# A change to a kernel

A Trainium2 kernel in raw Bass. Each change is traced through the code before it is run; then its result is given, and at the end why.

## The inputs

From the reference program:

~~~python
D_MODEL = 1024
BATCH = 1
SEQ = 512
DEPTH = 2
GRID_W = 64
CTX_LEN = 256
Q_BLOCK = 128
ROPE_BASE = 10000.0
LN_EPS = 1e-6
RMS_EPS = 1e-6
SUBLN_EPS = 1e-5
DA_HEADS = D_MODEL // 256
DA_DIM = 64
DA_VDIM = 2 * DA_DIM
MLA_HEADS = D_MODEL // 256
MLA_Q_RANK = D_MODEL // 4
MLA_KV_RANK = D_MODEL // 8
MLA_NOPE = 64
MLA_ROPE = 32
MLA_VDIM = 64
NA_HEADS = D_MODEL // 256
NA_DIM = 64
NA_KH = 8
NA_KW = 16
D_FF = 4 * D_MODEL
MIX_WIDTH = DA_HEADS * DA_VDIM + MLA_HEADS * MLA_VDIM + NA_HEADS * NA_DIM
IN_SIZES = (DA_HEADS * 2 * DA_DIM, DA_HEADS * 2 * DA_DIM, DA_HEADS * DA_VDIM,
            MLA_Q_RANK, MLA_KV_RANK, MLA_ROPE,
            NA_HEADS * NA_DIM, NA_HEADS * NA_DIM, NA_HEADS * NA_DIM)
IN_WIDTH = sum(IN_SIZES)
DN_ALPHA = (2.0 * DEPTH) ** 0.25
DN_BETA = (8.0 * DEPTH) ** -0.25
kernel_name = 'hybrid_parallel_head_dit_block'
_drawn_inputs = setup_inputs
def setup_inputs(seed: int = 0) -> dict:
    key = jax.random.key(seed)
    ks = jax.random.split(key, 24)
    def nrm(k, shape, s):
        return jax.random.normal(k, shape, jnp.float32) * s
    nl = DEPTH
    return {
        'x': nrm(ks[0], (BATCH, SEQ, D_MODEL), 1.0),
        'c': nrm(ks[1], (BATCH, D_MODEL), 1.0),
        'ctx': nrm(ks[2], (BATCH, CTX_LEN, D_MODEL), 1.0),
        'c_ctx': nrm(ks[3], (D_MODEL,), 1.0),
        'w_mod': nrm(ks[4], (nl, D_MODEL, 6 * D_MODEL), 0.5 * D_MODEL ** -0.5),
        'b_mod': nrm(ks[5], (nl, 6 * D_MODEL), 0.01),
        'w_in': nrm(ks[6], (nl, D_MODEL, IN_WIDTH), D_MODEL ** -0.5),
        'da_lam_q1': nrm(ks[7], (nl, DA_DIM), 0.1),
        'da_lam_k1': nrm(ks[8], (nl, DA_DIM), 0.1),
        'da_lam_q2': nrm(ks[9], (nl, DA_DIM), 0.1),
        'da_lam_k2': nrm(ks[10], (nl, DA_DIM), 0.1),
        'da_subln_g': 1.0 + nrm(ks[11], (nl, DA_VDIM), 0.01),
        'mla_q_norm_g': 1.0 + nrm(ks[12], (nl, MLA_Q_RANK), 0.01),
        'mla_w_uq': nrm(ks[13], (nl, MLA_Q_RANK, MLA_HEADS * (MLA_NOPE + MLA_ROPE)), MLA_Q_RANK ** -0.5),
        'mla_kv_norm_g': 1.0 + nrm(ks[14], (nl, MLA_KV_RANK), 0.01),
        'mla_w_ukv': nrm(ks[15], (nl, MLA_KV_RANK, MLA_HEADS * (MLA_NOPE + MLA_VDIM)), MLA_KV_RANK ** -0.5),
        'na_rpb': nrm(ks[16], (nl, NA_HEADS, 2 * NA_KH - 1, 2 * NA_KW - 1), 0.05),
        'w_out': nrm(ks[17], (nl, MIX_WIDTH, D_MODEL), DN_BETA * MIX_WIDTH ** -0.5),
        'ln1_g': 1.0 + nrm(ks[18], (nl, D_MODEL), 0.01),
        'ln1_b': nrm(ks[19], (nl, D_MODEL), 0.01),
        'w_ff1': nrm(ks[20], (nl, D_MODEL, D_FF), D_MODEL ** -0.5),
        'w_ff2': nrm(ks[21], (nl, D_FF, D_MODEL), DN_BETA * D_FF ** -0.5),
        'ln2_g': 1.0 + nrm(ks[22], (nl, D_MODEL), 0.01),
        'ln2_b': nrm(ks[23], (nl, D_MODEL), 0.01),
    }
def setup_inputs(seed=0):
    import zlib
    import numpy as np
    out = dict(_drawn_inputs(seed))
    spreads = {}
    factors = {'ctx': 3.088,
     'b_mod': 6.405,
     'da_lam_q1': 8.0,
     'da_lam_k1': 8.0,
     'da_lam_q2': 8.0,
     'da_lam_k2': 8.0,
     'da_subln_g': 8.0,
     'mla_q_norm_g': 8.0,
     'mla_w_uq': 7.913,
     'mla_kv_norm_g': 8.0,
     'mla_w_ukv': 3.166,
     'na_rpb': 64.0,
     'ln1_g': 4.079,
     'ln1_b': 4.091,
     'ln2_g': 3.907,
     'ln2_b': 4.03}
    for name, (base, spread) in spreads.items():
        noise = np.random.default_rng([zlib.crc32(name.encode()), seed]).standard_normal(out[name].shape)
        drawn = base * np.exp(spread * noise) if base else spread * noise
        out[name] = __import__('jax').numpy.asarray(drawn.astype(out[name].dtype))
    for name, factor in factors.items():
        out[name] = (out[name] * factor).astype(out[name].dtype)
    return out
~~~

## The kernel

This version passes the check below. Parts that the changes do not touch are left out, as marked.

~~~python
from contextlib import ExitStack
import numpy as np
import concourse.bass as bass
from concourse import mybir
P = 128
F32 = mybir.dt.float32
F32R = mybir.dt.float32r
ALU = mybir.AluOpType
ACT = mybir.ActivationFunctionType
AX = mybir.AxisListType
D = 1024
DEPTH = 2
GRID_W = 64
SEQ = 512
# ... lines 15 to 17 left out
LT = SEQ // P
NT = TOK // P
KT = D // P
HEADS = 4
HD = 64
DA_V = 2 * HD
ROPE = 32
MQ = HD + ROPE
Q_RANK, KV_RANK = D // 4, D // 8
NA_KH, NA_KW = 8, 16
D_FF = 4 * D
# ... lines 29 to 32 left out
ALPHA = (2.0 * DEPTH) ** 0.25
# ... lines 34 to 38 left out
UW = 256
# ... lines 40 to 44 left out
FG = 4
GF = FG * P
GROUPS = D_FF // GF
# ... lines 48 to 52 left out
V_BMOD, V_G1, V_B1, V_G2, V_B2, V_QN, V_KN, V_C, V_CC, V_ROWS = 0, 48, 56, 64, 72, 80, 82, 83, 91, 99
SHIFT1, SCALE1, GATE1, SHIFT2, SCALE2, GATE2 = (8 * i for i in range(6))
SKEW = 64 * 129
# ... lines 56 to 65 left out
        first = 0 if width == HD else HD
# ... lines 67 to 86 left out
def build(nc, A, out):
    ctx = ExitStack()
    with ctx:
        def sb(name, shape, dt=F32):
            return ctx.enter_context(nc.sbuf_tensor(name, shape, dt))
        def sem(name):
            return ctx.enter_context(nc.semaphore(name))
# ... lines 94 to 100 left out
        arena = sb("arena", [P, 20480])
        rot64, rot32 = sb("rot64", [P, P]), sb("rot32", [MQ, MQ])
        ident = sb("ident", [P, P])
        mod_rows = sb("mod_rows", [96, P])
        mask = sb("mask", [P, GRID_W])
        vec = [sb(f"vec{l}", [P, V_ROWS]) for l in range(DEPTH)]
        modv = [sb(f"modv{l}", [P, 48, 2]) for l in range(DEPTH)]
# ... lines 108 to 116 left out
        rms_st = sb("rms_st", [P, 2 * NT])
# ... lines 118 to 120 left out
        def ar(c, *dims, parts=P):
            n = int(np.prod(dims))
            v = arena[0:parts, c:c + n]
            if len(dims) == 2:
                v = v.rearrange("p (a b) -> p a b", b=dims[1])
            if len(dims) == 3:
                v = v.rearrange("p (a b c) -> p a b c", b=dims[1], c=dims[2])
            return v
        x_first, h32_first = ar(0, NT, D), ar(10240, 2, D)
        vrow, lamv, pad, lam_junk = ar(6144, DEPTH, P), ar(6400, 4 * DEPTH, HD), ar(6912, DEPTH, P), ar(7168, HD)
        wm_rings = [ar(12288, MR, KT, UW), ar(3584, MR, KT, UW)]
        mod_row = [[ar(c, D, parts=2) for c in cs] for cs in ((18432, 19456), (9728, 19456))]
        da_q, da_k, da_v = ar(0, HEADS, TOK), ar(3072, HEADS, TOK), ar(6144, NT, HEADS * DA_V)
        da_raw, da_t = ar(9216, 2, SEQ), ar(10240, 2, SEQ)
        cos64, sin64 = ar(11264, SEQ), ar(11776, SEQ)
        da_p, da_pt, da_y = ar(9216, 2, 2, TOK), ar(12288, 2, TOK), ar(13824, 2, 512)
        da_o, da_junk = ar(14848, 2, 128), ar(15104, 128)
        ml_q, ml_k, ml_v = ar(0, HEADS, TOK, parts=MQ), ar(3072, HEADS, TOK, parts=MQ), ar(6144, NT, 256)
# ... lines 139 to 145 stand in the diff
        na_q, na_k, na_v = ar(14848, 2, TOK), ar(16384, 2, TOK), ar(17920, NT, 256)
        na_p, na_pt, na_diag = ar(0, 2, 1, TOK), ar(1536, 2, TOK), ar(3072, 2, P)
        y_in = ar(10752, 512)
        acc, x_res = ar(0, NT, D), ar(6144, NT, D)
        h32 = ar(12288, 2, D)
# ... lines 151 to 153 left out
        psum = ctx.enter_context(nc.psum_tensor("psum", [P, 8 * 512], F32))
        def bank(b, n=512, parts=P, at=0):
            return psum[0:parts, b * 512 + at:b * 512 + at + n]
# ... lines 157 to 159 left out
        skew_dram = nc.dram_tensor("skew_scratch", [DEPTH, HEADS * 15, SKEW], F32).ap()
        pe_phase, act_phase, dve_phase, pool_phase = (sem(n) for n in ("pe_phase", "act_phase", "dve_phase", "pool_phase"))
        raw_landed = [sem("raw_landed0"), sem("raw_landed1")]
        w_hi_ready, w_lo_ready = sem("w_hi_ready"), sem("w_lo_ready")
        const_landed, ident_landed, lamv_landed, pad_landed = (sem(n) for n in ("const_landed", "ident_landed", "lamv_landed", "pad_landed"))
# ... lines 165 to 170 stand in the diff
        modv_ready, mod_rows_landed, mod_turned = sem("modv_ready"), sem("mod_rows_landed"), sem("mod_turned")
        lam_dot, lam_exp = sem("lam_dot"), sem("lam_exp")
# ... lines 173 to 175 left out
        T_Q = [NT if l < DEPTH - 1 else LT for l in range(DEPTH)]
# ... lines 177 to 179 left out
            def at(self, n):
                return self.sem, self.base + n
# ... lines 182 to 200 left out
        X0 = signals("ln", turned=NT, h_act=NT, h_dve=NT, hi=NT, lo=NT)
        x_first_landed = sem("x_first_landed")
        ML_PARTS = {T: [("rows", 6, t) for t in range(T)] + [("rows", 7, t) for t in range(NT)] for T in set(T_Q)}
        NA_PARTS = {T: [("features", u, i, c, n) for u in (8, 9) for i in range(2) for c, n in ((0, SEQ), (SEQ, CTX))
                        if u == 9 or c == 0 or T == NT] + [("rows", 10, t) for t in range(NT)] for T in set(T_Q)}
# ... lines 206 to 212 stand in the diff
        IN, ML, AT, YT, OP, LN, FF, BIAS = [], [], [], [], [], [], [], []
        for T in T_Q:
# ... lines 215 to 226 left out
            FF.append(signals("ff", hidden=GROUPS * FG, bank1_free=2 + GROUPS * FG, hid_hi=GROUPS * FG, hid_lo=2 + GROUPS * FG, squared=GROUPS * FG,
                              product=GROUPS * 2 * T, bank2_free=4 + GROUPS * 2 * T))
# ... lines 229 to 234 left out
        def fence(eng, l, name):
            n = phases[(l, name)]
            if n:
                for s in (pe_phase, act_phase, dve_phase, pool_phase):
                    eng.wait_ge(s, n)
        def in_unit(l, u):
            return l * N_UNITS + u
        def w_view(t, u, cols=UW):
            return t[:, u % 2, 0:KT * cols].rearrange("p (k n) -> p k n", n=cols)
# ... lines 244 to 249 stand in the diff
            def load(u, dst, src):
                if not isinstance(u, int) or u >= 2:
                    sp.wait_ge(w_lo_ready, u - 1)
                return sp.dma_start(dst, src)
            def projection(l, u):
                g = in_unit(l, u)
                if u < N_IN:
                    c, n = IN_UNITS[u]
                    src = A["w_in"][l, :, c:c + n]
                else:
                    c, n = (u - N_IN) * UW, UW
                    src = A["w_out"][l, :, c:c + n]
                load(g, w_view(w_raw, g, n), src.rearrange("(k p) n -> p k n", p=P)).then_inc(raw_landed[g % 2], 16)
            def b_row(v):
# ... lines 264 to 269 stand in the diff
                sp.wait_ge(row_added, VU * (v + 1))
                if v:
                    sp.wait_ge(mod_stored, 16 * v)
                sp.dma_start(mod_dram[l][:, m * D:(m + 1) * D], mod_row[l][v % 2]).then_inc(mod_stored, 16)
            def wmod(n):
# ... lines 275 to 277 left out
                if n % VU == VU - 1 and m >= 2 * VU - 1 and n != WM_FIRST + VU - 1:
                    store_row(n // VU - 1)
                if n >= MR:
# ... lines 281 to 294 stand in the diff
            for n in range(WM_FIRST, WM_FIRST + MR):
                wmod(n)
# ... lines 297 to 303 left out
            for l in range(DEPTH):
# ... lines 305 to 318 left out
                with sp.Fori(0, GROUPS) as i:
                    for k in range(FU):
                        s = (u0 + k) % 2
                        if k < 2:
                            src = A["w_ff1"][l, :, bass.ds(i * GF + k * UW, UW)].rearrange("(k p) n -> p k n", p=P)
                            dst = w_view(w_raw, s)
                        else:
                            src = A["w_ff2"][l, bass.ds(i * GF, GF), (k - 2) * 512:(k - 1) * 512].rearrange("(k p) n -> p k n", p=P)
                            dst = w_view_ff2(w_raw, s)
                        load(i * FU + (u0 + k), dst, src).then_inc(raw_landed[s], 16)
        @block.gpsimd
        def _(pool):
            def end():
# ... lines 332 to 342 stand in the diff
            pool.wait_ge(pad_zeroed, 2)
            for l in range(DEPTH):
                for i, name in enumerate(("da_lam_q1", "da_lam_k1", "da_lam_q2", "da_lam_k2")):
# ... lines 346 to 364 stand in the diff
                for qt in range(T_Q[l]):
# ... lines 366 to 371 left out
                for i, q in enumerate((s["y_stored0"], s["y_stored1"])):
                    pool.wait_ge(*q.at(16 * len(range(i, T_Q[l], 2))))
            def gain_rows(s, l, w):
                pool.dma_start(gain_row[:, 0, :], A["ln1_g" if w == 0 else "ln2_g"][l].partition_broadcast(P)).then_inc(s["gain_landed"].sem, 16)
                pool.dma_start(gain_row[:, 1, :], A["ln1_b" if w == 0 else "ln2_b"][l].partition_broadcast(P)).then_inc(s["gain_landed"].sem, 16)
# ... lines 377 to 381 left out
            def residual(s, t, src):
                pool.tensor_tensor(x_res[:, t, :], src[:, t, :], gain_row[:, 0, :], ALU.mult).then_inc(s["res_gained"].sem, 1)
                pool.wait_ge(*s["res_gained"].at(t + 1))
                pool.tensor_tensor(x_res[:, t, :], x_res[:, t, :], gain_row[:, 1, :], ALU.add).then_inc(s["res_ready"].sem, 1)
            def spreads(s, l):
                for t in range(T_Q[l]):
# ... lines 388 to 391 left out
                    pool.tensor_tensor(st[:, 16:17], st[:, 12:13], st[:, 15:16], ALU.mult).then_inc(s["stats"].sem, 1)
            for l in range(DEPTH):
# ... lines 394 to 406 stand in the diff
                pool.dma_start(sin32, A["k_sin32"]).then_inc(IN[l][1]["tables"].sem, 16)
                pool.wait_ge(*ML[l]["mean_squares"].at(1))
# ... lines 409 to 411 left out
                for rr in range(2):
                    for h in range(HEADS):
                        r = h * 15 + 1 - rr
                        src = skew_dram[l, r:r + 14, 63:63 + GRID_W * P].rearrange("j (q k) -> q j k", k=P)[:, :, 0:GRID_W]
                        dst = na_bias[rr * GRID_W:(rr + 1) * GRID_W, h, :].rearrange("p (j k) -> p j k", k=GRID_W)
# ... lines 417 to 432 left out
                for t in range(T_Q[l]):
# ... lines 434 to 440 stand in the diff
                        pool.wait_ge(*s[f"loaded{t}"].at(16))
# ... lines 442 to 453 left out
                    pool.dma_start(gain_row[:, 0, :], A["ln2_g"][l].partition_broadcast(P)).then_inc(s["gain_landed"].sem, 16)
                    pool.dma_start(gain_row[:, 1, :], A["ln2_b"][l].partition_broadcast(P)).then_inc(s["gain_landed"].sem, 16)
# ... lines 456 to 468 left out
        def _(act):
            def end():
                act.drain().then_inc(act_phase, 1)
            def split(u):
                if isinstance(u, int) and u >= DEPTH * N_UNITS:
                    return
                split_at(u % 2, u // 2)
# ... lines 476 to 478 left out
            def modulated(s, t, l, w, h):
                strm = 0 if t < LT else 1
                act.wait_ge(*s["turned"].at(t + 1))
                if t >= 2:
                    act.wait_ge(*s["lo"].at(t - 1))
                for k in range(4):
                    i = act.activation(h[:, t % 2, k * P:(k + 1) * P], bank(2 * (t % 2), P, at=k * P), ACT.Identity,
                                       bias=mod_b[l][w][:, k, strm:strm + 1], scale=mod_a[l][w][:, k, strm:strm + 1])
                i.then_inc(s["h_act"].sem, 1)
# ... lines 488 to 497 stand in the diff
            act.wait_ge(vec_ready, 1)
            act.activation(silu_tmp[:, :, :], vec[0][:, V_C:V_ROWS].rearrange("p (s k) -> p s k", k=KT), ACT.Exp, scale=-1.0).then_inc(silu_exp, 1)
            split(0)
# ... lines 501 to 525 left out
                        act.activation(dst[:, i, c:c + w], bank(7, w), ACT.Copy, scale=sc).then_inc(s["part_copied"].sem, 1)
# ... lines 527 to 529 left out
                        act.activation(dst, bank(7, w), ACT.Copy).then_inc(s["part_copied"].sem, 1)
# ... lines 531 to 582 left out
            for l in range(DEPTH):
# ... lines 584 to 586 left out
                s = IN[l][0]
                for i in range(8):
                    dst = da_q[:, i, :] if i < HEADS else da_k[:, i - HEADS, :]
# ... lines 590 to 595 stand in the diff
                        act.activation(da_v[:, t, u * UW:(u + 1) * UW], bank(4 + t % 2, UW), ACT.Copy).then_inc(s["v_copied"].sem, 1)
                    split(in_unit(l, 4 + u + 2))
# ... lines 598 to 634 left out
                for u in range(N_OUT - 1):
                    act.wait_ge(*OP[l]["product"].at((u + 1) * T))
                    split(in_unit(l, N_IN + u + 2))
                for t in range(T):
# ... lines 639 to 648 stand in the diff
                tokens = T * P
                u0 = in_unit(l, N_IN + N_OUT)
                act.drain().then_inc(s["bank1_free"].sem, 2)
                def hidden(i):
                    for a in range(2):
                        for j in (2 * a, 2 * a + 1):
                            act.wait_ge(*s["hidden"].at(i * FG + j + 1))
                            act.wait_ge(*s["hid_lo"].at(i * FG + j + 1))
                            act.activation(relu[:, j % 2, 0:tokens], bank(2 * (j % 2), tokens), ACT.Relu).then_inc(s["bank1_free"].sem, 1)
                            act.wait_ge(*s["bank1_free"].at(i * FG + j + 3))
# ... lines 659 to 661 left out
                def second(i, b):
                    act.wait_ge(*s["product"].at(i * (2 * T) + (b + 1) * T))
                    u = u0 + 2 + b + 2
                    split_at(u % 2, i * 2 + u // 2)
# ... lines 666 to 671 left out
                if l + 1 < DEPTH:
                    second(GROUPS - 1, 0)
                    for t in range(T):
# ... lines 675 to 683 stand in the diff
                end()
        @block.vector
        def _(dve):
# ... lines 687 to 689 left out
            def link(ins):
                steps[0] += 1
                ins.then_inc(dve_step, 1)
                dve.wait_ge(dve_step, steps[0])
            def split(u):
                if isinstance(u, int) and u >= DEPTH * N_UNITS:
                    return
                split_at(u, u % 2)
# ... lines 698 to 707 left out
            def modulation(i, b):
                l, first, last = MOD_COLUMNS[i]
                dve.wait_ge(mod_turned, i + 1)
                link(dve.tensor_copy(modv[l][:, first:last, :], bank(b, 2 * (last - first)).rearrange("p (s n) -> p n s", s=2)))
            def factors(l, w):
                sh, sc = (SHIFT1, SCALE1) if w == 0 else (SHIFT2, SCALE2)
                a, b = mod_a[l][w], mod_b[l][w]
                link(dve.tensor_scalar(a[:, :, :], modv[l][:, sc:sc + KT, :], 1.0, None, ALU.add))
                if w == 0 and l == 0:
                    dve.tensor_copy(b[:, :, :], modv[l][:, sh:sh + KT, :]).then_inc(modv_ready, 1)
                    dve.wait_ge(modv_ready, 1)
                    return
                v, g0, b0 = (vec[l], V_G1, V_B1) if w == 1 else (vec[l - 1], V_G2, V_B2)
                link(dve.tensor_tensor(b[:, :, :], a[:, :, :], v[:, b0:b0 + KT].unsqueeze(2).broadcast_to([P, KT, 2]), ALU.mult))
                link(dve.tensor_tensor(b[:, :, :], b[:, :, :], modv[l][:, sh:sh + KT, :], ALU.add))
                link(dve.tensor_tensor(a[:, :, :], a[:, :, :], v[:, g0:g0 + KT].unsqueeze(2).broadcast_to([P, KT, 2]), ALU.mult))
            def modulated(s, t, l, w, h):
                strm = 0 if t < LT else 1
                dve.wait_ge(*s["turned"].at(t + 1))
                if t >= 2:
                    dve.wait_ge(*s["lo"].at(t - 1))
                for k in range(4, 8):
                    i = dve.tensor_scalar(h[:, t % 2, k * P:(k + 1) * P], bank(2 * (t % 2) + 1, P, at=(k - 4) * P),
                                          mod_a[l][w][:, k, strm:strm + 1], mod_b[l][w][:, k, strm:strm + 1], ALU.mult, ALU.add)
                i.then_inc(s["h_dve"].sem, 1)
            def low(s, t, h):
                dve.wait_ge(*s["hi"].at(t + 1))
                tk = slice(t * P, (t + 1) * P)
                dve.tensor_tensor(xt_lo[:, :, tk], h[:, t % 2, :].rearrange("p (k n) -> p k n", n=P),
                                  xt_hi[:, :, tk].bitcast(F32), ALU.subtract).then_inc(s["lo"].sem, 1)
            dve.memset(rms_st[:, :], 1.0)
            dve.wait_ge(vec_turned, 1)
            dve.tensor_copy(vec[0][:, :], bank(4, V_ROWS)).then_inc(vec_ready, 1)
            dve.wait_ge(silu_exp, 1)
            link(dve.tensor_scalar(silu_tmp[:, :, :], silu_tmp[:, :, :], 1.0, None, ALU.add))
            link(dve.reciprocal(silu_tmp[:, :, :], silu_tmp[:, :, :]))
# ... lines 744 to 752 stand in the diff
                if t >= 1:
# ... lines 754 to 760 stand in the diff
                dve.tensor_tensor_reduce(lam_junk, lamv[:, 4 * l + 2, :], lamv[:, 4 * l + 3, :], 1.0, 0.0, ALU.mult, ALU.add, lam_tmp[:, 2 * l + 1:2 * l + 2]).then_inc(lam_dot, 1)
                dve.wait_ge(lam_dot, l + 1)
                dve.tensor_scalar(subln[l][:, :], subln[l][:, :], 1.0 - LAM_INIT[l], None, ALU.mult)
# ... lines 764 to 768 left out
            def rotate(s, i, rot_bank, parts, lo, raw, tmp, dst, cos, sin):
# ... lines 770 to 772 left out
                    dve.wait_ge(*s["done"].at(i))
                dve.tensor_tensor(tmp[r, 0, :], raw[r, i % 2, :], cos[r, :], ALU.mult)
# ... lines 775 to 780 stand in the diff
                        split(in_unit(l, parts[h // 2][1] + 2))
            def attention(l, g, nmaps, p, y, bias, parts, diag=None, y_hi=None, y_lo=None):
# ... lines 783 to 826 left out
                def finish(n):
# ... lines 828 to 836 left out
                    dve.tensor_scalar(st[:, 8:9], st[:, 7:8], SUBLN_EPS, None, ALU.add).then_inc(s["mean_square"].sem, 1)
                def sub_norm(n):
# ... lines 839 to 842 left out
                    dve.scalar_tensor_tensor(out=y[:, qt % 2, h * DA_V:(h + 1) * DA_V], in0=da_o[:, n % 2, :], scalar=att_st[:, n % 6, 9:10],
                                             in1=subln[l][:, :], op0=ALU.mult, op1=ALU.mult).then_inc(s["y"].sem, 1)
                if nmaps == 2:
                    maxima(0)
# ... lines 847 to 852 stand in the diff
                            sub_norm(n - 2)
                        if n >= 1:
# ... lines 855 to 877 left out
                            add_row(WMOD_UNITS + n)
# ... lines 879 to 887 stand in the diff
                    r = ml_rows[:, t, c:c + w]
# ... lines 889 to 894 stand in the diff
                st = ln_st[:, t, :]
                link(dve.bn_aggr(st[:, 12:14], st[:, 0:12]))
                dve.tensor_scalar(st[:, 12:13], st[:, 12:13], -1.0, None, ALU.mult)
                dve.tensor_scalar(st[:, 14:15], st[:, 13:14], LN_EPS, None, ALU.add).then_inc(s["variance"].sem, 1)
            for l in range(DEPTH):
# ... lines 900 to 903 left out
                for i in range(8):
                    dst = da_q[:, i, 0:SEQ] if i < HEADS else da_k[:, i - HEADS, 0:SEQ]
# ... lines 906 to 917 left out
                attention(l, 0, 2, da_p, da_y, None, ML_PARTS[T])
                end()
                fence(dve, l, "inB")
# ... lines 921 to 927 stand in the diff
                    rotate(s, h, 4 + h % 2, MQ, 0, ml_raw, ml_t, ml_q[:, h, 0:SEQ], cos32, sin32)
# ... lines 929 to 933 left out
                dve.tensor_tensor(ml_t[r, 0, :], ml_t[r, 0, :], ml_t[r, 1, :], ALU.add).then_inc(s["done"].sem, 1)
# ... lines 935 to 945 left out
                for u in range(N_OUT):
                    for t in range(T):
# ... lines 948 to 954 left out
                        ins = dve.scalar_tensor_tensor(out=acc[:, t, cols], in0=x_res[:, t, cols], scalar=ALPHA, in1=acc[:, t, cols], op0=ALU.mult, op1=ALU.add)
# ... lines 956 to 958 left out
                        if u == N_OUT - 1:
                            variance(s, t)
                            if t >= 2:
                                modulated(s, t - 2, l, 1, h32)
                            if t >= 3:
# ... lines 964 to 984 stand in the diff
                        for j in (2 * a, 2 * a + 1):
                            dve.wait_ge(*s["bank1_free"].at(i * FG + j + 3))
                            r = relu[:, j % 2, 0:tokens]
                            dve.tensor_tensor(squares[:, j % 2, 0:tokens], r, r, ALU.mult).then_inc(s["squared"].sem, 1)
                            dve.wait_ge(*s["squared"].at(i * FG + j + 1))
                            dve.wait_ge(*s["hid_hi"].at(i * FG + j + 1))
# ... lines 991 to 993 left out
                def added(i, b, t):
                    n = b * T + t
                    dve.wait_ge(*s["product"].at(i * (2 * T) + n + 1))
                    dst = acc[:, t, b * 512:(b + 1) * 512]
                    return dve.tensor_tensor(dst, dst, bank(4 + n % 4), ALU.add).then_inc(s["bank2_free"].sem, 1)
                def second_split(i, b):
                    split_at(i * FU + (u0 + 2 + b + 2), (u0 + b) % 2)
# ... lines 1001 to 1006 left out
                        dve.tensor_copy(acc[:, t, b * 512:(b + 1) * 512], bank(4 + n % 4)).then_inc(s["bank2_free"].sem, 1)
# ... lines 1008 to 1024 left out
                for b in range(2):
                    cols = slice(b * 512, (b + 1) * 512)
                    for t in range(T):
# ... lines 1028 to 1032 left out
                        if b == 1:
# ... lines 1034 to 1037 left out
                                continue
                            if t >= 2:
# ... lines 1040 to 1052 stand in the diff
        @block.tensor
        def _(pe):
            def end():
                pe.drain().then_inc(pe_phase, 1)
            def products(outs, lhs, rhs, start=True, stop=True):
                ks = lhs[0]
                for i, k in enumerate(ks):
                    l_hi, l_lo = lhs[1](k)
                    for n, (a, half) in enumerate(((l_hi, 0), (l_hi, 1), (l_lo, 0))):
                        for c, o in enumerate(outs):
                            ins = pe.matmul(o, a, rhs(k, c)[half], start=start and i == 0 and n == 0,
                                            stop=stop and i == len(ks) - 1 and n == 2)
                return ins
            def turn(s, t, rows):
                if t >= 2:
                    pe.wait_ge(*s["h_act"].at(t - 1))
                    pe.wait_ge(*s["h_dve"].at(t - 1))
                for k in range(KT):
                    ins = pe.transpose(bank(2 * (t % 2), P, at=k * P), rows[:, k * P:(k + 1) * P], ident[:, :])
                ins.then_inc(s["turned"].sem, 1)
            def wmod_unit(n):
# ... lines 1074 to 1077 left out
                for kt in range(KT):
                    ins = pe.matmul(bank(wmod_bank(n), UW, 2), silu[:, :, kt], wm_rings[l][:, k, kt, :], start=kt == 0, stop=kt == KT - 1)
                ins.then_inc(wm_used, 1)
            def turn_mod_rows(i, b):
                n = 2 * (MOD_COLUMNS[i][2] - MOD_COLUMNS[i][1])
                pe.wait_ge(mod_rows_landed, 32 * (i + 1))
                pe.transpose(bank(b, n), mod_rows[0:n, :], ident[0:n, 0:n]).then_inc(mod_turned, 1)
            pe.wait_ge(ident_landed, 16)
            pe.wait_ge(vrow_landed[0], 16 * 9)
            pe.transpose(bank(4, V_ROWS), vrow[0:V_ROWS, 0, :], ident[0:V_ROWS, 0:V_ROWS]).then_inc(vec_turned, 1)
            pe.wait_ge(silu_ready, 1)
# ... lines 1089 to 1100 stand in the diff
                return xt_hi[:, k, c0:c0 + n], xt_lo[:, k, c0:c0 + n]
            def weights_ready(u):
# ... lines 1103 to 1134 left out
                        ins.then_inc(s["part"].sem, 1)
# ... lines 1136 to 1218 left out
            for l in range(DEPTH):
# ... lines 1220 to 1252 left out
                attention(l, 0, 2, lambda h, m: da_q[m * HD:(m + 1) * HD, h, :], lambda h, m: da_k[m * HD:(m + 1) * HD, h, :],
                          da_v, da_p, da_pt, ML_PARTS[T])
                end()
# ... lines 1256 to 1262 stand in the diff
                        pe.wait_ge(*m["evacuated"].at(t - 1))
                    b = 4 + t % 2
# ... lines 1265 to 1268 left out
                    pe.transpose(bank(b, P, MQ, at=3 * P), ml_rows[:, t, Q_RANK + KV_RANK - HD:Q_RANK + KV_RANK + ROPE], ident[:, :]).then_inc(m["turned"].sem, 1)
# ... lines 1270 to 1311 left out
                for u in range(N_OUT):
                    g = in_unit(l, N_IN + u)
                    weights_ready(g)
                    for t in range(T):
# ... lines 1316 to 1318 left out
                        row_tile(g, t, UW, bank(4 + n % 4, UW), mixed_heads).then_inc(OP[l]["product"].sem, 1)
                        if u == N_OUT - 1 and t >= 2:
                            pe.wait_ge(*s["normed"].at(t - 1))
                            turn(s, t - 2, acc[:, t - 2, :])
                for t in range(T - 2, T):
                    pe.wait_ge(*s["normed"].at(t + 1))
# ... lines 1325 to 1331 stand in the diff
                u0 = in_unit(l, N_IN + N_OUT)
                def group(i, turned):
                    for a in range(2):
                        pe.wait_ge(w_lo_ready, i * FU + (u0 + a + 1))
                        for j in (2 * a, 2 * a + 1):
                            pe.wait_ge(*s["bank1_free"].at(i * FG + j + 1))
                            feature_tile(u0 + a, (j % 2) * P, l, False, 2 * (j % 2)).then_inc(s["hidden"].sem, 1)
# ... lines 1339 to 1354 stand in the diff
                with pe.Fori(0, GROUPS - 1) as i:
                    group(i, False)
                group(GROUPS - 1, l + 1 < DEPTH)
                if l + 1 < DEPTH:
                    for t in range(T - 2, T):
                        pe.wait_ge(*n1["normed"].at(t + 1))
# ... lines 1361 to 1379 left out
~~~

## The check

Each version is built for the chip and then run in the instruction-level simulator with its race detector on. The run must end, and the outputs must be finite and agree with the reference within bounds. A version can fail by a data race, a semaphore race, a deadlock, NaN or inf, wrong values, a read of memory that it has not written, or a refusal by the build. The simulator fills memory that was never written with NaN and refuses most reads of bytes that still belong to an earlier tile.

## Change 1, to the kernel above

~~~diff
--- before.py
+++ after.py
@@ -139,7 +139,7 @@
         ml_rows = ar(15232, NT, Q_RANK + KV_RANK + ROPE)
         ml_cq, ml_ckv, ml_kr = ar(7680, 2, TOK), ar(9216, TOK), ar(9984, TOK)
         ml_wq, ml_wkv = ar(10752, 2, HEADS * MQ), ar(11520, 512)
-        ml_raw, ml_t, ml_junk = ar(12032, 2, SEQ), ar(13056, 2, SEQ), ar(14080, Q_RANK)
+        ml_raw, ml_t, ml_junk = ar(12032, 2, SEQ), ar(13056, 2, SEQ), ar(17728, Q_RANK)
         cos32, sin32 = ar(17728, SEQ, parts=MQ), ar(18240, SEQ, parts=MQ)
         ml_p, ml_pt, ml_diag = ar(7680, 2, 1, TOK), ar(9216, 2, TOK), ar(10752, 2, P)
         na_bias = ar(11264, HEADS, 14 * GRID_W)
@@ -165,6 +165,7 @@
         vrow_landed = [sem("vrow_landed0"), sem("vrow_landed1")]
         wm_landed = [sem(f"wm_landed{i}") for i in range(MR)]
         wm_used = sem("wm_used")
+        first_turned = sem("first_turned")
         pad_zeroed, skew_written = sem("pad_zeroed"), sem("skew_written")
         b_landed, row_added, mod_stored = [sem("b_landed0"), sem("b_landed1")], sem("row_added"), sem("mod_stored")
         vec_turned, silu_exp, silu_ready, vec_ready = sem("vec_turned"), sem("silu_exp"), sem("silu_ready"), sem("vec_ready")
@@ -206,7 +207,7 @@
         VU = D // UW
         def wmod_bank(n):
             return 7 if n >= WMOD_UNITS else 6 + n % 2
-        MOD_COLUMNS = [(0, 0, 16), (0, 16, 48), (1, 0, 48)]
+        MOD_COLUMNS = [(0, 16, 48), (1, 0, 48)]
         def halves_beside(parts, items, n):
             h = 2 * len(parts)
             return range(n * h // items, (n + 1) * h // items)
@@ -244,6 +245,10 @@
         def w_view_ff2(t, u):
             return t[:, u % 2, :].rearrange("p (k n) -> p k n", n=512)
         ITEMS = [[(qt, h) for qt in range(T_Q[l]) for h in range(HEADS)] for l in range(DEPTH)]
+        def vec_rows(eng, l):
+            for r, src in ((V_C, A["c"][0]), (V_CC, A["c_ctx"]), (V_BMOD, A["b_mod"][l]), (V_G1, A["ln1_g"][l]), (V_B1, A["ln1_b"][l]),
+                           (V_G2, A["ln2_g"][l]), (V_B2, A["ln2_b"][l]), (V_QN, A["mla_q_norm_g"][l]), (V_KN, A["mla_kv_norm_g"][l])):
+                eng.dma_start(vrow[r:r + src.shape[0] // P, l, :], src.rearrange("(a p) -> a p", p=P)).then_inc(vrow_landed[l], 16)
         block = ctx.enter_context(nc.Block())
         @block.sync
         def _(sp):
@@ -264,6 +269,8 @@
                 l, m = v // 6, v % 6
                 if v >= 2:
                     sp.wait_ge(mod_stored, 16 * (v - 1))
+                if v in (2, 3):
+                    sp.wait_ge(first_turned, 1)
                 sp.dma_start(mod_row[l][v % 2], A["b_mod"][l, m * D:(m + 1) * D].partition_broadcast(2)).then_inc(b_landed[v % 2], 16)
             def store_row(v):
                 l, m = v // 6, v % 6
@@ -281,14 +288,16 @@
                     sp.wait_ge(wm_used, n - MR + 1)
                 sp.dma_start(wm_rings[l][:, n % MR, :, :], A["w_mod"][l, :, m * UW:(m + 1) * UW].rearrange("(k p) n -> p k n", p=P))\
                     .then_inc(wm_landed[n % MR], 16)
+            sp.dma_start(ident[:, :], A["k_ident"]).then_inc(ident_landed, 16)
+            vec_rows(sp, 0)
             b_row(0)
-            b_row(1)
             for n in range(MR):
                 wmod(n)
+            b_row(1)
             projection(0, 0)
-            projection(0, 1)
             for n in range(MR, WM_FIRST):
                 wmod(n)
+            projection(0, 1)
             store_row(1)
             projection(0, 2)
             projection(0, 3)
@@ -332,11 +341,6 @@
                 pool.drain().then_inc(pool_phase, 1)
             pool.memset(pad[:, :, :], 0.0).then_inc(pad_zeroed, 1)
             pool.memset(neg_half[:, :], -0.5).then_inc(pad_zeroed, 1)
-            def vec_rows(eng, l):
-                for r, src in ((V_C, A["c"][0]), (V_CC, A["c_ctx"]), (V_BMOD, A["b_mod"][l]), (V_G1, A["ln1_g"][l]), (V_B1, A["ln1_b"][l]),
-                               (V_G2, A["ln2_g"][l]), (V_B2, A["ln2_b"][l]), (V_QN, A["mla_q_norm_g"][l]), (V_KN, A["mla_kv_norm_g"][l])):
-                    n = src.shape[0] // P
-                    eng.dma_start(vrow[r:r + n, l, :], src.rearrange("(a p) -> a p", p=P)).then_inc(vrow_landed[l], 16)
             vec_rows(pool, 1)
             for t, name in ((rot64, "k_rot64"), (rot32, "k_rot32"), (mask, "k_mask")):
                 pool.dma_start(t[:, :], A[name]).then_inc(const_landed, 16)
@@ -346,19 +350,20 @@
                     pool.dma_start(lamv[:, 4 * l + i, :], A[name][l].partition_broadcast(P)).then_inc(lamv_landed, 16)
                 pool.dma_start(subln[l][:, :], A["da_subln_g"][l].partition_broadcast(P)).then_inc(lamv_landed, 16)
                 pool.dma_start(pad[0:HEADS * 15, l, 48:79], A["na_rpb"][l].rearrange("h y x -> (h y) x")).then_inc(pad_landed, 16)
-            pool.wait_ge(pad_landed, 16 * DEPTH)
-            for l in range(DEPTH):
-                dst = skew_dram[l].rearrange("r (q x) -> r q x", x=129)[:, :, 0:P]
-                src = pad[0:HEADS * 15, l, :].unsqueeze(1).broadcast_to([HEADS * 15, GRID_W, P])
-                pool.dma_start(dst, src).then_inc(skew_written, 16)
-            pool.wait_ge(skew_written, 16 * DEPTH)
+            def skew_tables():
+                pool.wait_ge(pad_landed, 16 * DEPTH)
+                for l in range(DEPTH):
+                    dst = skew_dram[l].rearrange("r (q x) -> r q x", x=129)[:, :, 0:P]
+                    src = pad[0:HEADS * 15, l, :].unsqueeze(1).broadcast_to([HEADS * 15, GRID_W, P])
+                    pool.dma_start(dst, src).then_inc(skew_written, 16)
+                pool.wait_ge(skew_written, 16 * DEPTH)
             def load_mod_rows(i):
                 l, first, last = MOD_COLUMNS[i]
                 pool.wait_ge(mod_stored, 16 * (6 * l + last // KT))
                 for strm in range(2):
                     pool.dma_start(mod_rows[strm * (last - first):(strm + 1) * (last - first), :],
                                    mod_dram[l, strm, first * P:last * P].rearrange("(n p) -> n p", p=P)).then_inc(mod_rows_landed, 16)
-            load_mod_rows(0)
+            pool.wait_ge(pad_landed, 16 * DEPTH)
             end()
             def store_y(l):
                 s = AT[l][0]
@@ -394,13 +399,15 @@
                 fence(pool, l, "inA")
                 pool.dma_start(cos64, A["k_cos64"]).then_inc(IN[l][0]["tables"].sem, 16)
                 pool.dma_start(sin64, A["k_sin64"]).then_inc(IN[l][0]["tables"].sem, 16)
+                if l == 0:
+                    skew_tables()
                 end()
                 fence(pool, l, "atA")
                 store_y(l)
                 end()
                 fence(pool, l, "inB")
                 if l == 0:
-                    load_mod_rows(1)
+                    load_mod_rows(0)
                 pool.dma_start(ml_wq[:, :, :], A["mla_w_uq"][l].rearrange("(k p) n -> p k n", p=P)).then_inc(ML[l]["weights"].sem, 16)
                 pool.dma_start(ml_wkv[:, :], A["mla_w_ukv"][l]).then_inc(ML[l]["weights"].sem, 16)
                 pool.dma_start(cos32, A["k_cos32"]).then_inc(IN[l][1]["tables"].sem, 16)
@@ -434,7 +441,7 @@
                     src = x_dram[t] if l else A["x"][0, t * P:(t + 1) * P, :] if t < LT else A["ctx"][0, (t - LT) * P:(t - LT + 1) * P, :]
                     pool.dma_start(x_res[:, t, :], src).then_inc(s[f"loaded{t}"].sem, 16)
                 if l == 0:
-                    load_mod_rows(2)
+                    load_mod_rows(1)
                 else:
                     pool.wait_ge(*s["gain_landed"].at(32))
                     for t in range(T_Q[l]):
@@ -488,10 +495,7 @@
                 act.wait_ge(*s["h_act"].at(t + 1))
                 act.wait_ge(*s["h_dve"].at(t + 1))
                 act.activation(xt_hi[:, :, t * P:(t + 1) * P], h[:, t % 2, :].rearrange("p (k n) -> p k n", n=P), ACT.Copy).then_inc(s["hi"].sem, 1)
-            act.dma_start(ident[:, :], A["k_ident"]).then_inc(ident_landed, 16)
-            for r, src in ((V_C, A["c"][0]), (V_CC, A["c_ctx"]), (V_BMOD, A["b_mod"][0]), (V_G1, A["ln1_g"][0]), (V_B1, A["ln1_b"][0]),
-                           (V_G2, A["ln2_g"][0]), (V_B2, A["ln2_b"][0]), (V_QN, A["mla_q_norm_g"][0]), (V_KN, A["mla_kv_norm_g"][0])):
-                act.dma_start(vrow[r:r + src.shape[0] // P, 0, :], src.rearrange("(a p) -> a p", p=P)).then_inc(vrow_landed[0], 16)
+            act.wait_ge(vrow_landed[0], 16 * 9)
             for t in range(NT):
                 src = A["x"][0, t * P:(t + 1) * P, :] if t < LT else A["ctx"][0, (t - LT) * P:(t - LT + 1) * P, :]
                 act.dma_start(x_first[:, t, :], src).then_inc(x_first_landed, 16)
@@ -590,6 +594,8 @@
                     in_tile(s, i, 2 * (i % 2), P, da_raw, dst, HD ** -0.5 if i < HEADS else 1.0, i >= HEADS or q_ctx)
                     if i % 2:
                         split(in_unit(l, i // 2 + 2))
+                if l == 0:
+                    act.wait_ge(skew_written, 16 * DEPTH)
                 for u in range(2):
                     for t in range(NT):
                         act.wait_ge(*s["v"].at(u * NT + t + 1))
@@ -639,10 +645,10 @@
                     norm(s, t)
                     if t >= 2:
                         modulated(s, t - 2, l, 1, h32)
+                for t in range(T - 2, T):
+                    modulated(s, t, l, 1, h32)
                 act.wait_ge(*OP[l]["product"].at(N_OUT * T))
                 split(in_unit(l, N_IN + N_OUT + 1))
-                for t in range(T - 2, T):
-                    modulated(s, t, l, 1, h32)
                 end()
                 fence(act, l, "ffn")
                 s = FF[l]
@@ -675,9 +681,9 @@
                         norm(n, t)
                         if t >= 2:
                             modulated(n, t - 2, l + 1, 0, h32)
-                    second(GROUPS - 1, 1)
                     for t in range(T - 2, T):
                         modulated(n, t, l + 1, 0, h32)
+                    second(GROUPS - 1, 1)
                 else:
                     for t in range(T):
                         norm(n, t)
@@ -744,9 +750,10 @@
             dve.tensor_tensor(silu[:, :, :], vec[0][:, V_C:V_ROWS].rearrange("p (s k) -> p s k", k=KT), silu_tmp[:, :, :], ALU.mult).then_inc(silu_ready, 1)
             for n in range(WM_FIRST):
                 add_row(n)
-                if n in (3, 5):
-                    split(n // 2 - 1)
-            modulation(0, 6)
+                if n in (4, 6):
+                    split(n // 2 - 2)
+            dve.wait_ge(first_turned, 1)
+            link(dve.tensor_copy(modv[0][:, 0:2 * KT, :], bank(5, 4 * KT).rearrange("p (n s) -> p n s", s=2)))
             factors(0, 0)
             for t in range(NT):
                 modulated(X0, t, 0, 0, h32_first)
@@ -754,7 +761,7 @@
                     low(X0, t - 1, h32_first)
             low(X0, NT - 1, h32_first)
             dve.wait_ge(vec_turned, DEPTH)
-            dve.tensor_copy(vec[1][:, :], bank(5, V_ROWS)).then_inc(vec_ready, 1)
+            dve.tensor_copy(vec[1][:, :], bank(4, V_ROWS)).then_inc(vec_ready, 1)
             dve.wait_ge(lamv_landed, 16 * 5 * DEPTH)
             for l in range(DEPTH):
                 link(dve.tensor_tensor_reduce(lam_junk, lamv[:, 4 * l, :], lamv[:, 4 * l + 1, :], 1.0, 0.0, ALU.mult, ALU.add, lam_tmp[:, 2 * l:2 * l + 1]))
@@ -775,6 +782,15 @@
                 dve.wait_ge(*s["rot"].at(i + 1))
                 link(dve.tensor_tensor(tmp[r, 1, :], psum[r, rot_bank * 512:rot_bank * 512 + SEQ], sin[r, :], ALU.mult))
                 dve.tensor_tensor(dst, tmp[r, 0, :], tmp[r, 1, :], ALU.add).then_inc(s["done"].sem, 1)
+            def mean_squares(l, n):
+                parts = ML_PARTS[T_Q[l]]
+                for h in halves_beside(parts, len(ITEMS[l]), n):
+                    if h % 2:
+                        _, u, t = parts[h // 2]
+                        k, c, w = (0, 0, Q_RANK) if u == 6 else (1, Q_RANK, KV_RANK)
+                        dve.wait_ge(*IN[l][1]["part_copied"].at(h // 2 + 1))
+                        r = ml_rows[:, t, c:c + w]
+                        link(dve.tensor_tensor_reduce(ml_junk[:, 0:w], r, r, 1.0 / w, 0.0, ALU.mult, ALU.add, rms_st[:, k * NT + t:k * NT + t + 1]))
             def beside(l, parts, n):
                 for h in halves_beside(parts, len(ITEMS[l]), n):
                     if h % 2 and (h // 2 + 1 == len(parts) or parts[h // 2 + 1][1] != parts[h // 2][1]):
@@ -847,6 +863,8 @@
                     for n in range(len(items) + 1):
                         if n < len(items):
                             mix(n)
+                        if n >= 1:
+                            mean_squares(l, n - 1)
                         if n + 1 < len(items):
                             maxima(n + 1)
                         if n >= 2:
@@ -879,9 +897,6 @@
             def norm_rows(l, n_q):
                 m = ML[l]
                 parts = [(k, c, w, t) for t in range(NT) for k, c, w in ((0, 0, Q_RANK), (1, Q_RANK, KV_RANK)) if k or t < n_q]
-                for k, c, w, t in parts:
-                    r = ml_rows[:, t, c:c + w]
-                    link(dve.tensor_tensor_reduce(ml_junk[:, 0:w], r, r, 1.0 / w, 0.0, ALU.mult, ALU.add, rms_st[:, k * NT + t:k * NT + t + 1]))
                 dve.tensor_scalar(rms_eps[:, :], rms_st[:, :], RMS_EPS, None, ALU.add).then_inc(m["mean_squares"].sem, 1)
                 dve.wait_ge(*m["rms"].at(1))
                 for k, c, w, t in parts:
@@ -889,6 +904,11 @@
                     ins = dve.tensor_scalar(r, r, rms_inv[:, k * NT + t:k * NT + t + 1], None, ALU.mult)
                     if k:
                         ins.then_inc(m["normed"].sem, 1)
+            def last_tiles(s, T, l, w):
+                for t in range(T - 2, T):
+                    modulated(s, t, l, w, h32)
+                    low(s, t - 1, h32)
+                low(s, T - 1, h32)
             def half_stats(t, k):
                 link(dve.bn_stats(ln_st[:, t, 6 * k:6 * k + 6], acc[:, t, k * 512:(k + 1) * 512]))
             def variance(s, t):
@@ -921,7 +941,7 @@
                 s, m = IN[l][1], ML[l]
                 norm_rows(l, T)
                 if l == 0:
-                    modulation(1, 7)
+                    modulation(0, 7)
                     factors(0, 1)
                 dve.wait_ge(*s["tables"].at(32))
                 for h in range(HEADS):
@@ -964,21 +984,18 @@
                                 low(s, t - 3, h32)
                     if u < N_OUT - 1:
                         split(in_unit(l, N_IN + u + 2))
+                last_tiles(s, T, l, 1)
                 split(in_unit(l, N_IN + N_OUT + 1))
-                low(s, T - 3, h32)
-                for t in range(T - 2, T):
-                    modulated(s, t, l, 1, h32)
-                    low(s, t, h32)
-                if l == 0:
-                    modulation(2, 7)
-                    factors(1, 0)
-                    factors(1, 1)
                 end()
                 fence(dve, l, "ffn")
                 s, n1 = FF[l], LN[l][1]
                 tokens = T * P
                 u0 = in_unit(l, N_IN + N_OUT)
                 dve.drain().then_inc(s["hid_lo"].sem, 2)
+                if l == 0:
+                    modulation(1, 7)
+                    factors(1, 0)
+                    factors(1, 1)
                 dve.drain().then_inc(s["bank2_free"].sem, 4)
                 def hidden(i):
                     for a in range(2):
@@ -1040,13 +1057,11 @@
                                 modulated(n1, t - 2, l + 1, 0, h32)
                             if t >= 3:
                                 low(n1, t - 3, h32)
-                    if l + 1 < DEPTH:
+                    if l + 1 < DEPTH and b == 0:
                         second_split(i, b)
                 if l + 1 < DEPTH:
-                    low(n1, T - 3, h32)
-                    for t in range(T - 2, T):
-                        modulated(n1, t, l + 1, 0, h32)
-                        low(n1, t, h32)
+                    last_tiles(n1, T, l + 1, 0)
+                    second_split(i, 1)
                 else:
                     out_gain(T - 1)
                 end()
@@ -1089,12 +1104,18 @@
             for n in range(WM_FIRST):
                 wmod_unit(n)
             pe.wait_ge(x_first_landed, 16 * NT)
-            for t in range(NT):
+            for t in range(2):
                 turn(X0, t, x_first[:, t, :])
-                if t == 1:
-                    turn_mod_rows(0, 6)
+            for v in range(2):
+                pe.wait_ge(row_added, VU * (v + 1))
+                for k in range(KT):
+                    ins = pe.transpose(bank(5, 2, at=2 * (v * KT + k)), mod_row[0][v][:, k * P:(k + 1) * P], ident[0:2, 0:2])
+            ins.then_inc(first_turned, 1)
+            for t in range(2, NT):
+                turn(X0, t, x_first[:, t, :])
             pe.wait_ge(vrow_landed[1], 16 * 9)
-            pe.transpose(bank(5, V_ROWS), vrow[0:V_ROWS, 1, :], ident[0:V_ROWS, 0:V_ROWS]).then_inc(vec_turned, 1)
+            pe.wait_ge(vec_ready, 1)
+            pe.transpose(bank(4, V_ROWS), vrow[0:V_ROWS, 1, :], ident[0:V_ROWS, 0:V_ROWS]).then_inc(vec_turned, 1)
             pe.wait_ge(const_landed, 16 * 3)
             end()
             def xt(k, c0, n):
@@ -1256,7 +1277,7 @@
                 fence(pe, l, "inB")
                 s, m = IN[l][1], ML[l]
                 if l == 0:
-                    turn_mod_rows(1, 7)
+                    turn_mod_rows(0, 7)
                 for t in range(NT):
                     pe.wait_ge(*m["normed"].at(t + 1))
                     if t >= 2:
@@ -1325,7 +1346,7 @@
                     turn(s, t, acc[:, t, :])
                 if l == 0:
                     pe.wait_ge(*OP[l]["gated"].at(N_OUT * T))
-                    turn_mod_rows(2, 7)
+                    turn_mod_rows(1, 7)
                 end()
                 fence(pe, l, "ffn")
                 s, n1 = FF[l], LN[l][1]
@@ -1339,16 +1360,27 @@
                     for b in range(2):
                         pe.wait_ge(w_lo_ready, i * FU + (u0 + 2 + b + 1))
                         wh, wl = w_view_ff2(w_hi, u0 + b), w_view_ff2(w_lo, u0 + b)
-                        for t in range(T):
+                        def part(t, js):
                             n = b * T + t
-                            pe.wait_ge(*s["bank2_free"].at(i * (2 * T) + n + 1))
-                            for j in range(FG):
+                            if js[0] == 0:
+                                pe.wait_ge(*s["bank2_free"].at(i * (2 * T) + n + 1))
+                            for j in js:
                                 if n == 0:
                                     pe.wait_ge(*s["hid_lo"].at(i * FG + j + 3))
                                 tk = slice(t * P, (t + 1) * P)
                                 ins = products([bank(4 + n % 4)], ([j], lambda k: (hid_hi[:, k, tk], hid_lo[:, k, tk])),
                                                lambda k, c: (wh[:, k, :], wl[:, k, :]), start=j == 0, stop=j == FG - 1)
-                            ins.then_inc(s["product"].sem, 1)
+                            if js[-1] == FG - 1:
+                                ins.then_inc(s["product"].sem, 1)
+                        first = 0
+                        if b == 0:
+                            first = 2
+                            for t in range(2):
+                                part(t, range(FG - 1))
+                            for t in range(2):
+                                part(t, range(FG - 1, FG))
+                        for t in range(first, T):
+                            part(t, range(FG))
                             if turned and b == 1 and t >= 2:
                                 pe.wait_ge(*n1["normed"].at(t - 1))
                                 turn(n1, t - 2, acc[:, t - 2, :])
~~~

### Trace

1. The diff, hunk by hunk.
- `ml_junk` moves from column 14080 to 17728.
- Semaphore `first_turned` is new.
- `MOD_COLUMNS` loses (0,0,16), so later indices drop by one.
- `vec_rows` moves ahead of the block.
- `b_row` gains a wait for v in (2,3).
- SP now loads `ident` and layer 0's rows, and its projections are reordered.
- Pool drops one row load and runs `skew_tables()` in phase inA.
- Pool's calls of `load_mod_rows` are renumbered.
- ACT waits on `vrow_landed[0]`, waits on `skew_written` before `da_v`, and moves two splits.
- DVE splits at n = 4 and 6, reads bank 5 for the first modulation, and reads bank 4 for `vec[1]`.
- `mean_squares` moves into the attention loop, `last_tiles` is new, and `modulation(1, 7)` moves into ffn.
- PE transposes `mod_row` into bank 5, turns `vec[1]` into bank 4, and splits the second FFN product into `part`.

2. `ml_junk` covers 17728..17984. `ml_rows` is 15232 + 6*416 = 17728, so the two touch without overlapping. The old place, 14080..14336, lies in `da_y` (13824..14848), which is live in this attention. Does the new place hit live data? `cos32` starts at 17728, but Pool loads it after `fence(pool, l, "inB")`, which waits for `dve_phase`; DVE's `end()` follows the attention. `na_k` ends at 17920 and `na_v` begins there, and both are filled from `NA_PARTS`, not from the `ML_PARTS` run beside this attention. The layer 0 weight ring reaches 18432, but it also covers `da_pt` and `ml_rows`, so it must be idle in this phase already. The fence lines close the table conflict.

3. `mean_squares` coverage. In layer 0 there are 6+6 = 12 parts, 24 halves and 24 items. Item 0 has h=0 and does nothing. Item 1 has h=1, part 0, unit 6, t=0, and waits `part_copied` at 1. Item 23 has h=23, part 11, unit 7, t=5, and waits at 12. The call `mean_squares(l, n - 1)` runs for n=1..24, so item 23 is included. In layer 1 there are 10 parts, 20 halves and 16 items; the last takes h=18,19 and waits at 10. The columns are (0,256) for unit 6 and (256,128) for unit 7, as in the removed loop. Each reduction is linked, so `ml_junk` and `rms_st` are ordered before `rms_eps` reads them.

4. Can that wait deadlock? DVE waits for a part of item n-1 after `mix(n)` and before `maxima(n + 1)`. `mix(n)` uses results of `maxima(n)`, which DVE has issued. A cycle would need the part of item n-1 to wait for `maxima(n+1)` or for something else that DVE issues after this wait. The PE and ACT attention loops are left out, so this cannot be fully closed; the printed lines show no such edge.

5. The start-up on SP. `wmod(3)` waits `wm_used` 1, and `wmod(7)` waits 5. With `WM_FIRST` = 8 (two rows of `VU` = 4), `wmod(7)` also calls `store_row(0)`, needing `row_added` 4. DVE reaches that before `split(0)` at n=4, whose data comes from `projection(0, 0)`, issued before `wmod(3)`. At n=6, `split(1)` needs `projection(0, 1)`, issued after `wmod(7)`, which needs only units 0..4 used and `row_added` 4. `store_row(1)` needs `row_added` 8, and add 7 follows `split(1)`, whose load precedes that store on SP. No cycle is found. `b_row(1)` has no wait and precedes everything that adds to row 1.

6. The first modulation. PE runs two `turn` calls into banks 0..3, waits `row_added` 4 then 8, and transposes [2,128] slices into `bank(5, 2, at=2 * (v * KT + k))`: columns 0,2,...,14 and 16,...,30. The operands are legal: fp32 [2,128] in, `ident[0:2, 0:2]`, [128,2] out. These 4-byte transposes lie outside the 2-byte pair rule that the Trainium skill's PSUM page describes, and nothing accumulates. DVE reads 32 columns as `(n s)`; index v*8+k puts shift in 0..7 and scale in 8..15, matching `SHIFT1` and `SCALE1`. `turn` for t=2 waits `h_act` 1, which follows `first_turned`; PE issued those transposes earlier. Does anything overwrite `mod_row` while PE reads it? `b_row(2)` and `b_row(3)` reuse both rows and now wait `first_turned`. That closes it.

7. Bank 4 for `vec[1]`. DVE's read of `vec[0]` from bank 4 raises `vec_ready`, and PE waits `vec_ready` 1 before writing it again. DVE then waits `vec_turned` 2. Bank 5 is read under `first_turned`, and that read is linked before DVE's phase end.

8. `skew_tables` now reads `pad` (6912..7168) in inA, where `da_v` covers 6144..9216. That is the dangerous overlap. The printed write of `da_v` is ACT's copy, preceded in layer 0 by `act.wait_ge(skew_written, 16 * DEPTH)`; both DMAs together give exactly 32. Pool does not wait for ACT between the inA fence and these DMAs. `pad` itself is settled before `end()` by the `pad_landed` wait. Layer 1 does not read it again.

9. Renumbering. `load_mod_rows(0)` waits `mod_stored` 96 and moves 64 rows; `turn_mod_rows(0, 7)` waits `mod_rows_landed` 32; `modulation(0, 7)` waits `mod_turned` 1. The second set uses 192, 64 and 2. No caller keeps an old number.

10. `modulation(1, 7)` in ffn reads bank 7 after PE's transpose. PE next uses bank 7 for a second product, which waits `bank2_free`; the initial 4 come from a DVE drain placed after the modulation. The first `hidden` tiles use `2 * (j % 2)`, banks 0 and 2. The drain orders the read.

11. `last_tiles`, T=6. The loop has left `lo` at 3 (tiles 0..2) and `h_dve` at 4. `modulated(4)` needs `lo` 3, then comes `low(3)`; `modulated(5)` needs `lo` 4, then `low(4)` and `low(5)`. The slots alternate: tile 4 writes slot 0 while tile 3 sits in slot 1. ACT asks for the same `lo` values and its `hi` needs `h_dve`, raised before the matching `low`. With T=4 the counts are 1 and 2 and hold likewise. Both engines put the split after these tiles, and PE needs neither split to turn them. In the FFN tail, `second_split(i, 1)` and `second(GROUPS - 1, 1)` likewise follow on both sides.

12. `part`. For b=0: t=0 then t=1 take j=0..2 in banks 4 and 5, then j=3 each, then t=2 onward in full. `start` holds only at j=0 and `stop` only at j=3. The two open groups are in separate banks, so one start flag cannot clear the other's bits. t=1 reads halves that t=0 already waited for, j=3 included. `product` rises in the order t=0, 1, 2; DVE's `added` takes them in that order. At b=1, `first` is 0, so tile coverage is complete.

13. No fault was found. The riskiest new access is `pad` under `da_v`, closed by ACT's `skew_written` wait; the `mod_row` reuse is closed by `first_turned`. What remains is the `part_copied` wait of step 4, where the deciding loops are unseen. The forecast is a pass.

Verdict before the run: it passes the check (chance of passing: 84 in 100).

### Result

The version passed the check.

## Why change 1 passed

A near version failed with a data race:

~~~text
RaceCondition: Single-core race (core 0)
WRITE(arena) without proper synchronization with prior op READ(arena) which is PE instruction #82, but this WRITE is only synchronized with PE instructions through #65. The current op is SDMA packets on HWDGE queue of SP (qSPDynamicHW) engines 0,1 (#26 on engine 0).
Prior Instruction I-6268 :  PE Matmult wait:S[row_added]>=4 out=[dt.float32@psum_set+2560:[[4096, 128], [1, 2]]] in=[dt.float32@ident_set:[[128, 2], [1, 2]], dt.float32@arena_set+18432:[[20480, 2], [1, 128]]] start_tensor_calc=True stop_tensor_calc=True is_transpose=True tile_size=(32, 128) tile_position=(0, 0) 
[cut]
~~~

From that version to this one:

~~~diff
--- before.py
+++ after.py
@@ -270,4 +270,6 @@
                 if v >= 2:
                     sp.wait_ge(mod_stored, 16 * (v - 1))
+                if v in (2, 3):
+                    sp.wait_ge(first_turned, 1)
                 sp.dma_start(mod_row[l][v % 2], A["b_mod"][l, m * D:(m + 1) * D].partition_broadcast(2)).then_inc(b_landed[v % 2], 16)
             def store_row(v):
~~~

The place that broke in the near version is the new PE read of `mod_row`. The transposes of `mod_row[0][v][:, k * P:(k + 1) * P]` read SBUF rows that `b_row(2)` and `b_row(3)` refill on SP through `mod_row[l][v % 2]`. The existing guard, `sp.wait_ge(mod_stored, 16 * (v - 1))`, shows only that the store has read the row; it says nothing of PE. This version adds `if v in (2, 3):` and `sp.wait_ge(first_turned, 1)`, and PE increments `first_turned` on the last of the 16 transposes. MATMULs complete in program order (the Trainium skill, TensorE page), so one increment covers both rows. SP issues later refills only after it has passed that wait.

The near version lacks only these two lines. Its message names a PE transpose waiting `row_added` at 4, reading `arena_set+18432`, the column of `mod_row[0][0]`, and writing psum 2560, which is 5 * 512, bank 5. The unordered write comes from SP's queue on engines 0,1, which fits a two-partition row. It is likely `b_row(2)`; the call is not printed.

The rule, from the message and the architecture page: engines run independently, so a write needs a semaphore tying it to every earlier reader on another engine.

The `pad` reuse under `da_v` is held by `act.wait_ge(skew_written, 16 * DEPTH)`; removing it was not run.

On a chip. No chip run of this version is shown, and a pass in the simulator leaves that open.

The trace in hindsight. The forecast was right. Step 6 decided it: it asked whether anything overwrites `mod_row` while PE reads it and closed that with `first_turned`, the wait that the near version lacks. The last step ranked `pad` first and this second.

Step 10 is false in "banks 0 and 2": ACT reads `bank(2 * (j % 2), tokens)` with `tokens = T * P`. With the trace's T=6 that is 768 columns, so banks 0–1 and 2–3. Bank 7 still stays clear.

Step 4 rested on left-out attention loops; the pass settles that the run meets no deadlock there. Step 5 used the ring depth and `WM_FIRST`, whose lines are left out. Steps 2 and 7 rest on phase fences whose table is not printed.

To carry over. When a change makes another engine read a staging buffer directly, check that each refill waits for that reader too: a wait on the old reader's completion, here the store's, does not cover it unless the old reader itself waited for the new one.
